# A change to a kernel

A Trainium2 kernel in raw Bass. Each change is traced through the code before it is run; then its result is given, and at the end why.

## The inputs

From the reference program:

~~~python
D_MODEL = 1024
BATCH = 1
SEQ = 512
DEPTH = 1
DEC_BATCH = 8
DEC_SEQ = 1
PAST_LEN = 4096
PAGE_SIZE = 128
D_MIX = D_MODEL
D_SSM = D_MIX // 2
D_GMLP = D_MIX - D_SSM
SSM_GROUP = 16
N_SSM_GROUPS = D_SSM // SSM_GROUP
SSM_STATE = 64
CHUNK = 128
N_GMLP_HEADS = 4
GMLP_HEAD = D_GMLP // N_GMLP_HEADS
N_EXPERT_GROUPS = 4
EXPERTS_PER_GROUP = 8
N_EXPERTS = N_EXPERT_GROUPS * EXPERTS_PER_GROUP
TOP_K_INNER = 2
D_EXPERT = D_MODEL // 2
D_IN = 2 * D_SSM + 2 * D_GMLP
EPS = 1e-6
DT_MIN = 1e-3
DT_MAX = 1e-1
kernel_name = 'hymba_s5_gmlp_hmoe_step'
~~~

The reference program's inputs, by name, type and shape:

~~~text
x_prompt: float32 [1, 512, 1024]
x_sample: float32 [8, 1, 1024]
state_ssm_re: float32 [1, 8, 32, 64]
state_ssm_im: float32 [1, 8, 32, 64]
norm1_g: float32 [1, 1024]
w_in: float32 [1, 1024, 2048]
lam_re: float32 [1, 32, 64]
lam_im: float32 [1, 32, 64]
log_dt: float32 [1, 32]
ssm_b_re: float32 [1, 32, 64, 16]
ssm_b_im: float32 [1, 32, 64, 16]
ssm_c_re: float32 [1, 32, 16, 64]
ssm_c_im: float32 [1, 32, 16, 64]
ssm_d: float32 [1, 32, 16]
gmlp_norm_g: float32 [1, 4, 128]
gmlp_w_s: float32 [1, 4, 128, 128]
gmlp_b_s: float32 [1, 4, 128]
out_norm_ssm_g: float32 [1, 512]
out_norm_gmlp_g: float32 [1, 512]
w_out: float32 [1, 1024, 1024]
norm2_g: float32 [1, 1024]
w_router_group: float32 [1, 1024, 4]
b_router_group: float32 [1, 4]
w_router_expert: float32 [1, 1024, 32]
b_router_expert: float32 [1, 32]
w_gate: float32 [1, 32, 1024, 512]
w_up: float32 [1, 32, 1024, 512]
w_down: float32 [1, 32, 512, 1024]
final_norm_g: float32 [1024]
~~~

## The kernel

This version passes the check below. Parts that the changes do not touch are left out, as marked.

~~~python
import itertools
import math
from contextlib import ExitStack
import concourse.bass as bass
from concourse import mybir
D = 1024
DS = 512
NP_, NS = 512, 8
NTOK = NP_ + NS
NT = 5
ROWS = [128, 128, 128, 128, NS]
KD = D // 128
NQ, NST = 16, 128
T = 4
NB = NP_ // T
# ... lines 16 to 18 left out
HALF = NTOK // 2
NH = 4
NG, EPG, NE = 4, 8, 32
DE = 512
C = 64
NX = 2 * NTOK // C
NSLOT, UNIT = 12, 4096
# ... lines 26 to 30 left out
EMPTY = 2048
ROW = DE + 4
# ... lines 33 to 39 left out
def build(nc, a, o):
    f32, i32, bf16 = mybir.dt.float32, mybir.dt.int32, mybir.dt.bfloat16
    ALU, ACT, AX = mybir.AluOpType, mybir.ActivationFunctionType, mybir.AxisListType
    ctx = ExitStack()
    with ctx:
        def sb(name, shape, dt=f32):
            return ctx.enter_context(nc.sbuf_tensor(name, shape, dt))
        def sem(name):
            return ctx.enter_context(nc.semaphore(name))
        x2_d = nc.dram_tensor("x2_d", (2 * NTOK, ROW), f32, kind="Internal").ap()
        y2_d = nc.dram_tensor("y2_d", (2 * NTOK, D), f32, kind="Internal").ap()
# ... lines 51 to 53 left out
        def cut(at, *shape):
            n = math.prod(shape)
            names = "abcde"[:len(shape)]
            return front_c[:, at:at + n].rearrange(f"p ({' '.join(names)}) -> p {' '.join(names)}",
                                                   **dict(zip(names, shape)))
# ... lines 59 to 70 left out
        U = at_word(7168, NQ, UC)
# ... lines 72 to 87 left out
        sT = at_word(22112, 4, NTOK)
# ... lines 89 to 98 left out
        rrow = at_word(46656, NTOK)
# ... lines 100 to 107 left out
        sigT = cut(0, 4, NTOK)
# ... lines 109 to 123 left out
        x2 = view(12288, NT, D)
        xg = at_word(45056, 2, ROW)
# ... lines 126 to 128 left out
        xgT = cut(2048, 2, KD, C)
        sg, hh = gated, gated
        gfb = at_word(4 * UNIT, D)
        y_kept = at_word(4 * UNIT + D, D)
        x2f = at_word(UNIT, 4, D)
        yin = at_word(2 * UNIT, 8, D)
        ident = sb("ident", [128, 128])
        tiny = sb("tiny", [128, 96])
        ss = tiny[:, 34:66].rearrange("p (a n) -> p a n", a=4)
        fx = tiny[:, 66:71]
        epsc = tiny[:, 71:72]
        halfpi = tiny[:, 72:73]
        half_ss, half_mean, second = (tiny[:, 74 + k:75 + k] for k in range(3))
        row_base = tiny[:, 77:78]
        root_of = tiny[:, 78:80]
        g2 = tiny[:, 84:92]
        st = at_word(LAST_SLOT, 64)
        def early(at, *shape):
# ... lines 147 to 151 left out
        LG = early(0, NT, 36)
# ... lines 153 to 156 left out
        entry = as_bf16(early(688, NT * 2 * NE)).rearrange("p (t j e w) -> p t j e w", t=NT, j=2, e=NE)
        pr = early(1008, 2, NE)
        tbl = small(0, NE, 2).bitcast(i32)
# ... lines 160 to 164 left out
        rs = small(116, 8, NT)
        m8 = small(156, NT, 8)
        rowid = small(196, NT, 2)
# ... lines 168 to 171 left out
        ex = early(1372, NT, NG + 1)
        row_oh = as_bf16(small(268, NT * C)).rearrange("p (t j c) -> p t j c", t=NT, j=2)
# ... lines 174 to 187 left out
        rank_at = early(1160, C)
        ids = cut(1792, 4, 2 * NE)
        ohb = as_bf16(at_word(46144, NT * 16)).rearrange("p (t e) -> p t e", t=NT)
# ... lines 191 to 196 left out
        picks = small(268, NP_ + 32)
        tokens = cut(0, NTOK)[64:128]
        x2_root = tiny[:, 0:20].rearrange("p (t w) -> p t w", w=4)
        of_last = early(1224, 2, NT, 2, 2)
        cw3 = as_bf16(early(1264, NT * 2 * 4)).rearrange("p (t j e w) -> p t j e w", t=NT, j=2, e=2)
# ... lines 202 to 207 stand in the diff
        psB = ctx.enter_context(nc.psum_tensor("psB", [128, 4, 512], f32))
        in_k = [sem(f"in_k{k}") for k in range(KD // 2)]
        x_in = [sem(f"x_in{u}") for u in range(2)]
        w_full = [sem(f"w_full{s}") for s in range(NSLOT)]
        pk_in, b_in, mid_in = map(sem, "pk_in b_in mid_in".split())
        st_out = sem("st_out")
        consts, ws_masked = sem("consts"), sem("ws_masked")
        dve_step, act_step, pool_step = sem("dve_step"), sem("act_step"), sem("pool_step")
        ms_rdy, xg_rdy, dt_rdy, ang_rdy, trig_rdy, rms_rdy, diag_rdy, rs_ps, hn_rdy = map(
            sem, "ms_rdy xg_rdy dt_rdy ang_rdy trig_rdy rms_rdy diag_rdy rs_ps hn_rdy".split())
        vb_ps, vbp_ps, vb_ev, z4_rdy, vbs_sum = map(
            sem, "vb_ps vbp_ps vb_ev z4_rdy vbs_sum".split())
        ptst_rdy, qt_rdy, turn_rdy, rot_rdy = map(sem, "ptst_rdy qt_rdy turn_rdy rot_rdy".split())
        xa_ps, ua_copied, ub_copied, pt_ps, pt_copied, m_ps, m_copied, v_ps, v_used = map(
# ... lines 222 to 231 stand in the diff
            sem, "n2sq n2rt rest_in x2T_ps x2T_ev lg_ps lg_ev wr_rdy rt_rdy".split())
        ex_in, ex_out, oh_rdy, pre_ps, tot_ps, slot_rdy, tbl_ps, tbl_rdy = map(
            sem, "ex_in ex_out oh_rdy pre_ps tot_ps slot_rdy tbl_ps tbl_rdy".split())
# ... lines 235 to 240 stand in the diff
        y_out = [sem(f"y_out{u}") for u in range(2)]
        xgT_ps, xgT_ev, gu_ps, sg_rdy, h_done, hT_ps, hT_ev, dn_ps, y_cp = map(
            sem, "xgT_ps xgT_ev gu_ps sg_rdy h_done hT_ps hT_ev dn_ps y_cp".split())
        y_in = [sem(f"y_in{t}") for t in range(NT)]
        x2_out, root_out, zero_out, tokens_rdy, cw3_rdy, cw_ps, picks_rdy, rest_out, y_last = map(
# ... lines 246 to 250 left out
        ORDER = (0, 4, 1, 2, 3)
        LAST_PS = [psA[:, 0:2, :], psA[:, 2:4, :], psB[:, 0:2, :], psA[:, 0:2, :], psB[:, 2, 0:D // 4]]
        ROW_SUMS = psB[:, 3, 0:1]
        IN_PSUM = (0, 3)
# ... lines 255 to 260 left out
        def place_of(e, j):
            q = UNITS.index((e, j))
# ... lines 263 to 268 stand in the diff
        def as4(s):
            return ring[s].rearrange("p (k n) -> p k n", k=4)
        def by_pair(ps):
# ... lines 272 to 275 left out
        def u_copy(ql, e, half):
            ps = (psA, psB)[half]
            src = ps[32 * ql:32 * ql + 32, :, 0:256].rearrange("p (m h) (b j) -> p j m h b", h=2, j=T)[:, 3 - e]
            dst = U[32 * e:32 * e + 32, :, NS:NS + NB].rearrange("p (x l) (h b) -> p l x h b", l=4, h=2)[:, ql, 2 * half:2 * half + 2]
            return dst, src
        U_SAMPLE = {3: 0, 0: NS + NB}
        def u_sample(ql, e, half):
            at, ps = U_SAMPLE[e], (psA, psB)[half]
            src = ps[32 * ql:32 * ql + 32, :, 256:256 + NS].rearrange("p (m h) n -> p h m n", h=2)[:, 1]
            dst = U[32 * e:32 * e + 32, :, at:at + NS].rearrange("p (x l) n -> p l x n", l=4)[:, ql, 2 * half:2 * half + 2]
# ... lines 286 to 292 stand in the diff
            if not isinstance(n, int) or n > 0:
                eng.wait_ge(y_out[u], n * 16)
        @block.sync
        def _(sp):
# ... lines 297 to 362 left out
            reuse_tile(3)
            sp.wait_ge(wo_used, 1)
# ... lines 365 to 381 stand in the diff
                s = q % NSLOT
                k0, k1 = PIECES[s][n]
                sp.dma_start(ring[s][:, 2 * DE * k0:2 * DE * k1],
                             (w_dn[e] if j == 2 else w_gu[2 * e + j])[:, 2 * DE * k0:2 * DE * k1]).then_inc(w_full[s], 16)
# ... lines 386 to 405 left out
            sp.dma_start(gfb, a["final_norm_g"].unsqueeze(0).to_broadcast([128, D])).then_inc(rest_in, 16)
            sp.wait_ge(gu_ps, NE - 2)
            sp.wait_ge(tokens_rdy, 3)
# ... lines 409 to 415 stand in the diff
            for t in range(2):
                residual(t)
            sp.wait_ge(rest_out, 2)
            for u in range(2):
                sp.wait_ge(y_out[u], 16 * (NE // 2 - 1))
            for t in range(4):
# ... lines 422 to 432 stand in the diff
            sp.wait_ge(f_out, 16 * 8)
        @block.scalar
        def _(act):
            A = nc.scalar.activation
            steps = [0]
            def link(ins):
                steps[0] += 1
                ins.then_inc(act_step, 1)
                act.wait_ge(act_step, steps[0])
# ... lines 442 to 498 left out
            r0, r1 = (rot[:, r].rearrange("p q b -> p (q b)") for r in range(2))
# ... lines 500 to 534 left out
            for m in range(4):
# ... lines 536 to 538 left out
                A(uT[:, m, :].rearrange("p (a n) -> p a n", a=2), psA[:, 2 * (m % 2):2 * (m % 2) + 2, 0:HALF], ACT.Gelu).then_inc(u_ev, 1)
# ... lines 540 to 542 left out
            def y_gelu(ql):
# ... lines 544 to 563 stand in the diff
                A(squared[n % 2][0:r], x2[0:r, t, :], ACT.Square, accum_out=ss[0:r, 0, t:t + 1]).then_inc(n2sq, 1)
                act.wait_ge(n2sq, n + 1)
                A(ss[0:r, 1, t:t + 1], ss[0:r, 0, t:t + 1], ACT.Sqrt, scale=1.0 / D, bias=epsc[0:r, :]).then_inc(n2rt, 1)
# ... lines 567 to 594 left out
            A(squared[0][:, 512:1024], x2[:, 3, 512:1024], ACT.Square, accum_out=ss[:, 0, 3:4]).then_inc(n2sq, 1)
            act.wait_ge(n2sq, NT + 1)
            act.wait_ge(rt_rdy, NT)
            A(ss[:, 1, 3:4], ss[:, 0, 3:4], ACT.Sqrt, scale=1.0 / D, bias=half_mean).then_inc(n2rt, 1)
# ... lines 599 to 605 stand in the diff
                    A(xsg[64:128], other[0:64, 1, :], ACT.Silu, scale=xxg[0:64, DE:DE + 1]).then_inc(xx_sg, 1)
                    act.wait_ge(xx_hT, x + 1)
                    A(xhT, other[:, 2, 0:256].rearrange("p (k c) -> p k c", k=4), ACT.Copy).then_inc(xx_hTev, 1)
                    act.wait_ge(xx_dn, x + 1)
                    A(xyst, other[:, 0, :], ACT.Copy).then_inc(xx_y, 1)
            def tile_step(s, i, u, before=True, ahead=None):
                ps, other = (psA, psB)[u], (psA, psB)[1 - u]
                x0 = act.value_load(xb[0:1, bass.ds(s, 1)], min_val=0, max_val=NX)
                x1 = act.value_load(xb[0:1, bass.ds(s + 1, 1)], min_val=0, max_val=NX)
                further(x0, x1, other)
                act.wait_ge(gu_ps, s + 1)
                A(sg[64:128, u, :], ps[0:64, 1, :], ACT.Silu, scale=root_of[0:64, u:u + 1]).then_inc(sg_rdy, 1)
                if before:
                    tail(s - 1, i, 1 - u, ahead)
            def tail(s, n_stored, u, ahead=None):
                ps = (psA, psB)[u]
# ... lines 622 to 636 left out
            x0, x1, x2_ = (act.value_load(xb[0:1, NE - 2 + k:NE - 1 + k], min_val=0, max_val=NX) for k in range(3))
# ... lines 638 to 674 left out
        def _(dve):
            V = nc.vector
            steps = [0]
            def link(ins):
                steps[0] += 1
                ins.then_inc(dve_step, 1)
                dve.wait_ge(dve_step, steps[0])
            def tt(out, x, y, op):
                return V.tensor_tensor(out, x, y, op)
# ... lines 684 to 862 left out
            def add_square(sq, ready, m):
# ... lines 864 to 867 left out
                else:
                    ins.then_inc(ready, 1)
            for m in range(4):
                dve.wait_ge(u_ev, m + 1)
                tt(uT[:, m, :], uT[:, m, :], sT[:, m, :], ALU.mult).then_inc(yb_rdy, 1)
# ... lines 873 to 879 stand in the diff
                V.scalar_tensor_tensor(mixB[:, m, :], uT[:, m, :], gab[:, 4 + m:5 + m], rrow, ALU.mult, ALU.mult).then_inc(mixb_rdy, 1)
            for ql in range(4):
                dve.wait_ge(y_ev, ql + 1)
# ... lines 883 to 885 left out
                ins = V.tensor_copy(mixA[32 * ql:32 * ql + 32, :, NP_:NTOK], yg[0:32, ql, :, 0:NS])
            link(ins)
            for m in range(4):
# ... lines 889 to 895 stand in the diff
                ins.then_inc(mixa_rdy, 1)
            dve.wait_ge(mixa_rdy, 4)
# ... lines 898 to 954 left out
            def place(n, t):
                r = ROWS[t]
                dve.wait_ge(pre_ps, (2, 2, 4, 4, 5)[n])
                before = psA[0:r, 1, 32 * n:32 * n + NE].unsqueeze(1).to_broadcast([r, 2, NE])
# ... lines 959 to 985 left out
            def add_half(h):
                dve.wait_ge(o_ps, NT + h)
                half = x2[:, 3, 512 * h:512 * h + 512]
                tt(half, own[3][:, h, :], half, ALU.add).then_inc(o_ev, 1)
            dve.wait_ge(x_in[1], X_ROWS[1] * 16)
            add_half(0)
            place(3, 2)
# ... lines 993 to 1000 stand in the diff
                high, row, less = (ids[:, k, 0:n] for k in range(3))
                link(V.tensor_scalar(high, hi, 16.0, row_base, ALU.mult, ALU.add))
                link(V.scalar_tensor_tensor(row, lo, 2.0, high, ALU.mult, ALU.add))
# ... lines 1004 to 1014 stand in the diff
            dve.wait_ge(tot_ps, 1)
            link(V.tensor_scalar(xt, psB[:, 2, 0:NE], 1.0 / C, -(C / 2 + 0.5) / C, ALU.mult, ALU.add))
            link(V.tensor_scalar(xt, xt, MAGIC, None, ALU.add))
# ... lines 1018 to 1023 stand in the diff
            link(V.tensor_reduce(W(Wq), over, AX.X, ALU.add))
            V.tensor_scalar(W(Wm), W(Wq), 0.5, None, ALU.is_lt)
            link(V.scalar_tensor_tensor(W(Wr), W(Wq), float(-C), W(Wp), ALU.mult, ALU.add))
# ... lines 1027 to 1044 left out
            def xT_copy(s, u):
                dve.wait_ge(xgT_ps, s + 1)
                V.tensor_copy(root_of[:, u:u + 1], xg[:, u, DE:DE + 1])
                turned_rows(xgT[:, u], (psA, psB)[u][:, 0, :]).then_inc(xgT_ev, 1)
# ... lines 1049 to 1052 left out
            def further(x0, x1, ps, other, turned=False):
                with dve.If(x0 < x1), dve.Fori(x0, x1) as x:
                    if not turned:
                        further_xT(x, ps)
                    dve.wait_ge(xx_sg, x + 1)
                    gated_by(xhh[0:64], xsg[64:128], other[64:128, 1, :], xxg[64:128, DE:DE + 1]).then_inc(xx_h, 1)
                    if turned:
                        with dve.If(x + 1 < x1):
                            further_xT(x + 1, ps)
            def tile_step(s, u, early=False):
                ps, other = (psA, psB)[u], (psA, psB)[1 - u]
                x0 = dve.value_load(xb[0:1, bass.ds(s, 1)], min_val=0, max_val=NX)
                x1 = dve.value_load(xb[0:1, bass.ds(s + 1, 1)], min_val=0, max_val=NX)
                further(x0, x1, ps, other)
                if early:
                    xT_copy(s + 1, 1 - u)
                dve.wait_ge(sg_rdy, s + 1)
# ... lines 1070 to 1079 stand in the diff
            link(V.tensor_scalar(R(3), ex[:, :, NG], 1.0, None, ALU.add))
            link(V.reciprocal(R(3), R(3)))
            link(tt(cw[:, 0, :], R(3), R(2), ALU.mult))
# ... lines 1083 to 1087 left out
            for k in range(3):
                link(V.tensor_copy(cw3[:, :, :, :, k], left))
                if k < 2:
# ... lines 1091 to 1097 stand in the diff
            dve.wait_ge(cw_ps, 1)
            V.tensor_copy(tok_cw[:, 0:2], tbl[0:C, NE - 2:NE, 0])
            link(V.tensor_reduce(tok_cw[:, 2:4], psB[0:C, 3, 0:8].rearrange("c (e w) -> c e w", e=2)[:, :, 0:3], AX.X, ALU.add))
# ... lines 1101 to 1115 left out
            x0, x1, x2_ = (dve.value_load(xb[0:1, NE - 2 + k:NE - 1 + k], min_val=0, max_val=NX) for k in range(3))
# ... lines 1117 to 1124 left out
            def add_rows(t):
                dve.wait_ge(y_in[t], 48 if t < 4 else 64 + 128)
                acc, rows, by = ((x2f[:, t, :], yin[:, 2 * t:2 * t + 2, :], cw[:, :, t]) if t < 4
# ... lines 1128 to 1159 left out
        def _(pool):
            G = nc.gpsimd
            steps = [0]
            def link(ins):
                steps[0] += 1
                ins.then_inc(pool_step, 1)
                pool.wait_ge(pool_step, steps[0])
            def tt(out, x, y, op):
                return G.tensor_tensor(out, x, y, op)
# ... lines 1169 to 1194 left out
            G.memset(zeros, 0.0).then_inc(consts, 1)
            pool.wait_ge(dec_used, 4)
            link(G.memset(trib, 1.0))
            G.memset(oneb, 1.0)
            G.affine_select(out=trib, in_=trib, compare_op=ALU.is_gt, fill=0.0, base=0,
# ... lines 1200 to 1220 stand in the diff
                                            in_=src, in_offset=None, bounds_check=4 * NTOK - 1, oob_is_err=False)
            def wait_before(signal, count):
# ... lines 1223 to 1230 stand in the diff
                gather(xg[:, u, :], ig[:, u:u + 1]).then_inc(xg_in[u], 16)
            def store(s, n_stored, u):
                stored(pool, n_stored, u)
                G.tensor_copy(isc[:, u:u + 1], tbl[:, bass.ds(s, 1), 1]).then_inc(is_rdy, 1)
# ... lines 1235 to 1237 left out
            def fetch_further(x):
# ... lines 1239 to 1243 left out
                gather(xxg, igx[:, 0:1]).then_inc(xx_in, 16)
            def further(x0, x1):
                with pool.If(x0 < x1), pool.Fori(x0, x1) as x:
                    wait_before(xx_y, x + 1)
                    scatter(xyst, igx[:, 1:2]).then_inc(xx_out, 16)
# ... lines 1249 to 1264 stand in the diff
            pool.wait_ge(tokens_rdy, 1)
            pool.wait_ge(xtbl_rdy, 1)
# ... lines 1267 to 1282 left out
            x0, x1, x2_ = (pool.value_load(xb[0:1, NE - 2 + k:NE - 1 + k], min_val=0, max_val=NX) for k in range(3))
# ... lines 1284 to 1292 left out
        def _(pe):
            def mm(out, lhsT, rhs, start, stop):
                return nc.tensor.matmul(out, lhsT, rhs, start=start, stop=stop, skip_group_check=True)
# ... lines 1296 to 1299 left out
            def keep_busy(n, out=psB[:, 1, 0:128]):
                for k in range(n):
                    mm(out, ident[:, :], ident[:, :], True, True)
# ... lines 1303 to 1391 left out
            def y_wave(ql):
# ... lines 1393 to 1396 left out
                if ql >= 2:
                    pe.wait_ge(y_ev, ql - 1)
                for m in range(4):
                    q = 4 * m + ql
                    out = by_pair(psB)[:, 4 * (ql % 2) + m, 0:YC]
                    mm(out, MT[:, q, :], U[:, q, 0:YC], True, False)
# ... lines 1403 to 1416 stand in the diff
            mix = [mixA, mixB]
            def out_half(t, j, halves=(0, 1)):
# ... lines 1419 to 1457 left out
            def count_before(n, t):
# ... lines 1459 to 1461 left out
                for m in range(n):
                    b = ORDER[m]
                    mm(out, oneb[0:ROWS[b], 0:r], ohb[0:ROWS[b], b, :], m == 0, False)
                mm(out, trib[0:r, 0:r], ohb[0:r, t, :], n == 0, True).then_inc(pre_ps, 1)
            pe.wait_ge(w_full[6], 32)
# ... lines 1467 to 1473 stand in the diff
            out_half(0, 0).then_inc(o_ps, 1)
            for k in range(4):
# ... lines 1476 to 1498 left out
            out_half(3, 0, (0,)).then_inc(o_ps, 1)
            pe.wait_ge(slot_rdy, 2)
            count_before(2, 1)
# ... lines 1502 to 1511 stand in the diff
            count_before(4, 3)
            for n in range(NT):
# ... lines 1514 to 1523 stand in the diff
                    r = ROWS[t]
                    for g in range(2):
                        ins = mm(psA[C * g:C * g + C, 3, 128:128 + 2 * (NX + 1)], row_oh[0:r, t, j, :],
                                 xentry[0:r, 2 * t + j].rearrange("p x w -> p (x w)"), n == 0, n == 2 * NT - 1)
                ins.then_inc(xtbl_ps, 1)
            def x_T(out, x):
# ... lines 1530 to 1539 stand in the diff
                    w = as8(unit)
                    mm(out[0:64], xT[:, k, :], w[:, 2 * (k % 4), :], k == 0, k == KD - 1)
                    ins = mm(out[64:128], xT[:, k, :], w[:, 2 * (k % 4) + 1, :], k == 0, k == KD - 1)
                    if k == 3 and half:
                        ins.then_inc(half, 1)
                    if k in (0, 1, 5) and half and e == 0:
                        ins.then_inc(gu_part, 1)
                return ins
# ... lines 1548 to 1551 left out
            def down(out, hT_, e):
                unit, count = place_of(e, 2)
# ... lines 1554 to 1558 left out
            def wait_before(signal, count):
                count = count if isinstance(count, int) else pe.to_reg(count)
                pe.wait_ge(slot_rdy, 1)
                pe.wait_ge(signal, count)
            def turn_further(x, ps):
                wait_before(xx_in, (x + 1) * 16)
# ... lines 1565 to 1572 stand in the diff
                    if n_h:
                        pe.wait_ge(h_done, n_h)
                    gate_up(other[:, 1, :], xxgT, e).then_inc(xx_gu, 1)
                    if n_xT:
                        keep_busy(8, ps[:, 2, 0:128])
                    wait_before(xx_h, x + 1)
                    h_T(other[:, 2, :], xhh[0:64]).then_inc(xx_hT, 1)
                    pe.wait_ge(xx_hTev, x + 1)
                    if n_xT:
                        pe.wait_ge(xgT_ev, n_xT)
                    down(other[:, 0, :], xhT, e).then_inc(xx_dn, 1)
                    if turned:
                        with pe.If(x + 1 < x1):
                            used_further(x + 1)
                            turn_further(x + 1, ps)
                    else:
                        used_further(x + 1)
            def turn_rows(s):
                wait_before(xg_in[s % 2], (s // 2 + 1) * 16)
# ... lines 1592 to 1603 stand in the diff
                    turn_rows(s + 1)
                x_next = bound(s + 2)
                if before:
# ... lines 1607 to 1627 stand in the diff
            pe.wait_ge(h_done, NE - 2)
            h_T(psB[:, 2, :], hh[0:64, 1, :]).then_inc(hT_ps, 1)
            turn_rows(NE - 1)
            pe.wait_ge(xgT_ev, NE - 1)
# ... lines 1632 to 1637 left out
            gate_up(psA[:, 1, :], xgT[:, 0], NE - 2).then_inc(gu_ps, 1)
            with pe.If(x0 < x1):
                used_further(x1)
            pe.wait_ge(xgT_ev, NE)
            further(x1, x2_, psB, psA, NE - 1, n_xT=NE, n_h=NE - 1)
# ... lines 1643 to 1649 stand in the diff
            h_T(psB[:, 2, :], hh[0:64, 1, :]).then_inc(hT_ps, 1)
            pe.wait_ge(hT_ev, NE)
            down(psB[:, 3, :], hT[:, 1], NE - 1).then_inc(dn_ps, 1)
            def kept(t, halves=(0, 1)):
# ... lines 1654 to 1660 stand in the diff
            def rest(t):
                pe.wait_ge(f_acc, t + 1)
                for h in range(2):
                    mm(LAST_PS[t][:, h, :], ident[:, :], x2f[:, t, 512 * h:512 * h + 512], True, False)
            rest(0)
# ... lines 1666 to 1672 stand in the diff
            pe.wait_ge(f_done, 1)
# ... lines 1674 to 1730 left out
~~~

## The check

Each version is built for the chip and then run in the instruction-level simulator with its race detector on. The run must end, and the outputs must be finite and agree with the reference within bounds. A version can fail by a data race, a semaphore race, a deadlock, NaN or inf, wrong values, a read of memory that it has not written, or a refusal by the build. The simulator fills memory that was never written with NaN and refuses most reads of bytes that still belong to an earlier tile.

## Change 1, to the kernel above

~~~diff
--- before.py
+++ after.py
@@ -202,6 +202,10 @@
         tok_cw = tiny[64:128, 92:96]
         WQ = D // 4
         xq, yq0, yq1, gfq = (at_word(4 * UNIT + 2 * D + WQ * k, WQ) for k in range(4))
+        first_row = tiny[:, 26:27].bitcast(i32)
+        first_ids = tiny[:, 27:30]
+        not_first = tiny[:, 30:31]
+        first_rows = cut(960, C)
         cwq, sumq, rootq, scaleq = tiny[:, 20:22], tiny[:, 22:23], tiny[:, 23:24], tiny[:, 24:25]
         same_row = early(1408, 32)
         psA = ctx.enter_context(nc.psum_tensor("psA", [128, 4, 512], f32))
@@ -222,10 +226,10 @@
             sem, "xa_ps ua_copied ub_copied pt_ps pt_copied m_ps m_copied v_ps v_used".split())
         ga_ps, sig_ev, gr, vbn, dec_rdy, dec_used, h_rdy, h0_rdy, hout_rdy = map(
             sem, "ga_ps sig_ev gr vbn dec_rdy dec_used h_rdy h0_rdy hout_rdy".split())
-        s_ps, s_ev, ub_ps, u_ev, yb_rdy, sqb_rdy, sumb_ps, rtb_rdy, mixb_rdy = map(
-            sem, "s_ps s_ev ub_ps u_ev yb_rdy sqb_rdy sumb_ps rtb_rdy mixb_rdy".split())
-        y_ps, y_ev, ya_rdy, sqa_rdy, suma_ps, rta_rdy, mixa_rdy = map(
-            sem, "y_ps y_ev ya_rdy sqa_rdy suma_ps rta_rdy mixa_rdy".split())
+        s_ps, s_ev, ub_ps, u_ev, yb_rdy, sqb_rdy, sum_ps, sum_rt, mixb_rdy = map(
+            sem, "s_ps s_ev ub_ps u_ev yb_rdy sqb_rdy sum_ps sum_rt mixb_rdy".split())
+        y_ps, y_ev, ya_rdy, sqa_rdy, mixa_rdy = map(
+            sem, "y_ps y_ev ya_rdy sqa_rdy mixa_rdy".split())
         o_ps, o_ev, o_sc = sem("o_ps"), sem("o_ev"), sem("o_sc")
         wo_used = sem("wo_used")
         n2sq, n2rt, rest_in, x2T_ps, x2T_ev, lg_ps, lg_ev, wr_rdy, rt_rdy = map(
@@ -235,6 +239,7 @@
         iota_rdy, vals_rdy, xslot_rdy, xtbl_ps, xtbl_rdy = map(
             sem, "iota_rdy vals_rdy xslot_rdy xtbl_ps xtbl_rdy".split())
         gu_half, ig_rdy, is_rdy, gu_part = map(sem, "gu_half ig_rdy is_rdy gu_part".split())
+        first_ps, first_rdy, last_out = map(sem, "first_ps first_rdy last_out".split())
         xx_ig, xx_in, xx_T, xx_Tev, xx_gu, xx_sg, xx_h, xx_hT, xx_hTev, xx_dn, xx_y, xx_out = map(
             sem, ("xx_ig xx_in xx_T xx_Tev xx_gu xx_sg xx_h xx_hT xx_hTev xx_dn xx_y xx_out").split())
         xg_in = [sem(f"xg_in{u}") for u in range(2)]
@@ -263,6 +268,7 @@
             before = PRIOR.get(q % NSLOT, 0) + (len(PIECES.get(q % NSLOT, (0,))) - 1 if q >= NSLOT else 0)
             return q % NSLOT, (q // NSLOT + 1 + before) * 16
         X_ROWS = [3, 2]
+        BASE = (0, 128, 256, 384 + NS, 384)
         IN_GROUP = [0, 1, 2, 2, 3, 3, 3, 3]
         def as8(s):
             return ring[s].rearrange("p (k n) -> p k n", k=KD)
@@ -286,7 +292,7 @@
             return dst, src
         own = {0: psA[:, 2:4, :], 1: psB[:, 0:2, :], 2: psB[:, 2:4, :], 3: psA[:, 2:4, :], 4: psA[:, 0:2, :]}
         def x2_rows(t):
-            return x2_d[256 * t:256 * t + 2 * ROWS[t], :].rearrange("(p h) n -> p h n", h=2)
+            return x2_d[2 * BASE[t]:2 * (BASE[t] + ROWS[t]), :].rearrange("(p h) n -> p h n", h=2)
         def halves(v):
             return v.rearrange("p (a n) -> p a n", a=2)
         def stored(eng, n, u):
@@ -365,17 +371,17 @@
             load(6)
             load_blocks(10, 1, 3)
             sp.wait_ge(o_ev, NT)
-            sp.dma_start(x2_rows(3)[:, 0, 0:DE], x2[:, 3, 0:DE]).then_inc(x2_out, 16)
+            sp.dma_start(x2_rows(3)[:, 0, 0:DE], x2[:, 3, 0:DE]).then_inc(last_out, 16)
             sp.wait_ge(o_ps, NT + 1)
             load_blocks(7, 0, 2)
             sp.wait_ge(o_ev, NT + 1)
-            sp.dma_start(x2_rows(3)[:, 1, 0:DE], x2[:, 3, DE:D]).then_inc(x2_out, 16)
+            sp.dma_start(x2_rows(3)[:, 1, 0:DE], x2[:, 3, DE:D]).then_inc(last_out, 16)
             sp.wait_ge(rt_rdy, NT + 1)
-            sp.dma_start(x2_rows(3)[:, :, DE:ROW], x2_root[:, 3:4, :].to_broadcast([128, 2, 4])).then_inc(root_out, 16)
+            sp.dma_start(x2_rows(3)[:, :, DE:ROW], x2_root[:, 3:4, :].to_broadcast([128, 2, 4])).then_inc(last_out, 16)
             load_blocks(7, 2, 4)
             load_blocks(10, 3, 4)
-            sp.wait_ge(x2_out, 16 * (NT + 1))
-            sp.wait_ge(xg_in[0], 16)
+            sp.wait_ge(last_out, 16 * 3)
+            sp.wait_ge(xgT_ps, 1)
             load_blocks(9, 3, 4)
             def load_piece(q, n):
                 e, j = UNITS[q]
@@ -409,7 +415,7 @@
             for k in range(4):
                 at = slice(32 * k, 32 * k + NS)
                 sp.dma_start(gfq[at], a["final_norm_g"][WQ * k:WQ * k + WQ].unsqueeze(0).to_broadcast([NS, WQ])).then_inc(rest_in, 16)
-                sp.dma_start(xq[at], x2_d[2 * NP_:2 * NTOK, WQ * (k % 2):WQ * (k % 2) + WQ].rearrange("(r h) n -> r h n", h=2)[:, k // 2]).then_inc(y_in[4], 16)
+                sp.dma_start(xq[at], x2_d[2 * BASE[4]:2 * (BASE[4] + NS), WQ * (k % 2):WQ * (k % 2) + WQ].rearrange("(r h) n -> r h n", h=2)[:, k // 2]).then_inc(y_in[4], 16)
             sp.wait_ge(rest_out, 1)
             def residual(t):
                 sp.dma_start(x2f[0:ROWS[t], t, :].rearrange("p (h n) -> p h n", h=2), x2_rows(t)[:, :, 0:DE]).then_inc(y_in[t], 16)
@@ -422,11 +428,11 @@
                 if t >= 2:
                     residual(t)
                 for c in range(2):
-                    r0 = c * NTOK + t * 128
+                    r0 = c * NTOK + BASE[t]
                     sp.dma_start(yin[0:ROWS[t], 2 * t + c, :], y2_d[r0:r0 + ROWS[t], :]).then_inc(y_in[t], 16)
             for q in range(4):
                 for c in range(2):
-                    sp.dma_start((yq0, yq1)[c][32 * q:32 * q + NS], y2_d[c * NTOK + NP_:c * NTOK + NTOK, WQ * q:WQ * q + WQ]).then_inc(y_in[4], 16)
+                    sp.dma_start((yq0, yq1)[c][32 * q:32 * q + NS], y2_d[c * NTOK + BASE[4]:c * NTOK + BASE[4] + NS, WQ * q:WQ * q + WQ]).then_inc(y_in[4], 16)
             for t in range(4):
                 sp.wait_ge(f_done, t + 1 if t < 3 else NT)
                 sp.dma_start(o[0][0, t * 128:(t + 1) * 128, :], x2f[:, t, :]).then_inc(f_out, 16)
@@ -544,20 +550,20 @@
                 act.wait_ge(y_ps, ql + 1)
                 bank = 2 * (ql % 2)
                 A(yg[:, ql], by_pair(psB)[:, 2 * bank:2 * bank + 4, 0:YC], ACT.Gelu).then_inc(y_ev, 1)
-            def root_of_sums(ready):
-                A(rrow.rearrange("p (a n) -> p a n", a=2), psA[:, 0:2, 0:HALF], ACT.Sqrt, scale=1.0 / DS, bias=epsc[:, :]).then_inc(ready, 1)
+            def root_of_sums():
+                A(rrow.rearrange("p (a n) -> p a n", a=2), psA[:, 0:2, 0:HALF], ACT.Sqrt, scale=1.0 / DS, bias=epsc[:, :]).then_inc(sum_rt, 1)
             y_gelu(0)
-            act.wait_ge(sumb_ps, 1)
+            act.wait_ge(sum_ps, 1)
             act.wait_ge(zero_out, 32)
-            root_of_sums(rtb_rdy)
+            root_of_sums()
             for ql in range(1, 4):
                 y_gelu(ql)
             for m in range(4):
                 act.wait_ge(ya_rdy, m + 1)
                 A(sigT[:, m, :], mixA[:, m, :], ACT.Square).then_inc(sqa_rdy, 1)
-            act.wait_ge(suma_ps, 1)
+            act.wait_ge(sum_ps, 2)
             act.wait_ge(mixb_rdy, 4)
-            root_of_sums(rta_rdy)
+            root_of_sums()
             def square(n, t):
                 r = ROWS[t]
                 act.wait_ge(o_ev, n + 1)
@@ -599,7 +605,7 @@
             act.wait_ge(ex_in, 1)
             A(ex[:, :, :], ex[:, :, :], ACT.Exp).then_inc(ex_out, 1)
             A(fx[:, 0:1], epsc[:, :], ACT.Silu)
-            act.wait_ge(xtbl_rdy, 1)
+            act.wait_ge(xslot_rdy, 1)
             def further(x0, x1, other):
                 with act.If(x0 < x1), act.Fori(x0, x1) as x:
                     act.wait_ge(xx_gu, x + 1)
@@ -873,7 +879,7 @@
                 if m >= 2:
                     add_square(sT, sqb_rdy, m - 1)
             add_square(sT, sqb_rdy, 3)
-            dve.wait_ge(rtb_rdy, 1)
+            dve.wait_ge(sum_rt, 1)
             link(V.reciprocal(rrow, rrow))
             dve.wait_ge(ub_ps, 4)
             for m in range(4):
@@ -889,7 +895,7 @@
                 tt(mixA[:, m, :], mixA[:, m, :], sigT[:, m, :], ALU.mult).then_inc(ya_rdy, 1)
             for m in range(1, 4):
                 add_square(sigT, sqa_rdy, m)
-            dve.wait_ge(rta_rdy, 1)
+            dve.wait_ge(sum_rt, 2)
             link(V.reciprocal(rrow, rrow))
             for m in range(4):
                 ins = V.scalar_tensor_tensor(mixA[:, m, :], mixA[:, m, :], gab[:, m:m + 1], rrow, ALU.mult, ALU.mult)
@@ -993,8 +999,19 @@
             dve.wait_ge(n2sq, NT)
             V.tensor_scalar(half_mean, half_ss, 1.0 / D, EPS, ALU.mult, ALU.add).then_inc(rt_rdy, 1)
             add_half(1)
+            dve.wait_ge(first_ps, 1)
+            high, row, less = (first_ids[:, k:k + 1] for k in range(3))
+            link(V.tensor_scalar(high, psA[:, 0, 0:1], 16.0, row_base, ALU.mult, ALU.add))
+            link(V.scalar_tensor_tensor(row, psA[:, 0, 1:2], 2.0, high, ALU.mult, ALU.add))
+            link(V.tensor_scalar(less, row, float(2 * NTOK), float(-2 * NTOK), ALU.is_ge, ALU.mult))
+            tt(first_row, less, row, ALU.add).then_inc(first_rdy, 1)
             root(4, 3)
             top_two(4, 3)
+            dve.wait_ge(oh_rdy, NT)
+            link(V.tensor_scalar(not_first, ohb[:, 3, 0:1], -4096.0, 4096.0, ALU.mult, ALU.add))
+            dve.wait_ge(pre_ps, 5)
+            V.scalar_tensor_tensor(first_rows, rank_at, not_first, psA[:, 1, 32 * 4:32 * 4 + 1].to_broadcast([128, C]),
+                                   ALU.add, ALU.is_equal).then_inc(first_rdy, 1)
             place(4, 3)
             def rows_of(out, ps, n):
                 hi, lo = (ps[:, 0:2 * n].rearrange("c (t w) -> c t w", w=2)[:, :, w] for w in range(2))
@@ -1004,11 +1021,6 @@
                 link(V.tensor_scalar(less, row, float(2 * NTOK), float(-2 * NTOK), ALU.is_ge, ALU.mult))
                 tt(out[:, :, 0], less, row, ALU.add).then_inc(tbl_rdy, 1)
                 return V.tensor_copy(out[:, :, 1], row)
-            dve.wait_ge(tbl_ps, 1)
-            rows_of(tbl, psA[:, 3, :], NE)
-            R = lambda j: rs[:, j, :]
-            tt(ex[:, :, 0:NG], LG[:, :, 0:NG], R(0).unsqueeze(2).to_broadcast([128, NT, NG]), ALU.subtract)
-            tt(ex[:, :, NG], m8[:, :, 1], m8[:, :, 0], ALU.subtract).then_inc(ex_in, 1)
             W = lambda ap: ap.rearrange("p t j -> p (t j)")
             xt, xs, d, one = (xrow[:, m, :] for m in range(4))
             V.memset(xb[0:1, 0:1], 0)
@@ -1018,6 +1030,19 @@
             link(V.tensor_scalar(xt, xt, -MAGIC, 0.0, ALU.add, ALU.max))
             link(V.tensor_tensor_scan(xs, one32, xt, 0.0, ALU.mult, ALU.add))
             V.tensor_copy(xb[0:1, 1:NE + 1], xs[0:1]).then_inc(xslot_rdy, 1)
+            def first_xT_copy(h, ready):
+                tt(xgT[:, 0, 4 * h:4 * h + 4, :], psA[:, 2 * h, 0:4 * C].rearrange("p (j c) -> p j c", c=C),
+                   g2[:, 4 * h:4 * h + 4].unsqueeze(2).to_broadcast([128, 4, C]), ALU.mult).then_inc(ready, 1)
+            dve.wait_ge(first_ps, 2)
+            first_xT_copy(0, first_rdy)
+            dve.wait_ge(tbl_ps, 1)
+            rows_of(tbl, psA[:, 3, :], NE)
+            dve.wait_ge(xgT_ps, 1)
+            tt(root_of[:, 0:1], xg[:, 0, DE:DE + 1], psB[:, 0, 0:1], ALU.add)
+            first_xT_copy(1, xgT_ev)
+            R = lambda j: rs[:, j, :]
+            tt(ex[:, :, 0:NG], LG[:, :, 0:NG], R(0).unsqueeze(2).to_broadcast([128, NT, NG]), ALU.subtract)
+            tt(ex[:, :, NG], m8[:, :, 1], m8[:, :, 0], ALU.subtract).then_inc(ex_in, 1)
             link(tt(d, xs, xt, ALU.subtract))
             over = xprod.rearrange("p a e -> p (a e)")[:, 0:2 * NT * 8].rearrange("p (a k) -> p a k", k=8)
             link(tt(over, W(Wp).unsqueeze(2).to_broadcast([128, 2 * NT, 8]), thr.unsqueeze(1).to_broadcast([128, 2 * NT, 8]), ALU.is_ge))
@@ -1070,10 +1095,10 @@
                 gated_by(hh[0:64, u, :], sg[64:128, u, :], ps[64:128, 1, :], root_of[64:128, u:u + 1]).then_inc(h_done, 1)
                 if not early:
                     xT_copy(s + 1, 1 - u)
-            xT_copy(0, 0)
             dve.wait_ge(xtbl_ps, 1)
             rows_of(tblx, psA[:, 3, 128:512], NX + 1).then_inc(xtbl_rdy, 1)
             dve.wait_ge(xtbl_rdy, 1)
+            tile_step(0, 0, early=True)
             dve.wait_ge(ex_out, 1)
             link(V.tensor_reduce(R(1), ex[:, :, 0:NG], AX.X, ALU.add))
             link(V.reciprocal(R(2), R(1)))
@@ -1091,7 +1116,6 @@
                     link(V.tensor_copy(part, cw3[:, :, :, :, k]))
                     link(tt(left, left, part, ALU.subtract))
             V.memset(cw3[:, :, :, :, 3], 0.0).then_inc(cw3_rdy, 1)
-            tile_step(0, 0, early=True)
             tile_step(1, 1)
             dve.wait_ge(zero_out, 32)
             dve.wait_ge(tokens_rdy, 1)
@@ -1200,21 +1224,24 @@
                             pattern=[[1, 128]], channel_multiplier=-1)
             G.iota(iot, [[1, C]], base=0, channel_multiplier=0, allow_small_or_imprecise_dtypes=True).then_inc(iota_rdy, 1)
             pool.wait_ge(st_out, 16 * 5)
-            pool.wait_ge(rta_rdy, 1)
+            pool.wait_ge(sum_rt, 2)
             at = rank_at.rearrange("p (g k i) -> p g k i", g=2, k=16)
             G.iota(at[:, :, :, 0], [[32, 2], [1, 16]], base=0, channel_multiplier=0, allow_small_or_imprecise_dtypes=True)
             G.iota(at[:, :, :, 1], [[32, 2], [-1, 16]], base=31, channel_multiplier=0, allow_small_or_imprecise_dtypes=True)
             for j in range(2):
-                ins = G.iota(rowid[:, :, j], [[128, NT]], base=j * NTOK - EMPTY, channel_multiplier=1,
-                             allow_small_or_imprecise_dtypes=True)
+                for t, (step, count) in ((0, (128, 3)), (3, (BASE[4] - BASE[3], 2))):
+                    ins = G.iota(rowid[:, t:t + count, j], [[step, count]], base=j * NTOK - EMPTY + BASE[t], channel_multiplier=1,
+                                 allow_small_or_imprecise_dtypes=True)
             ins.then_inc(vals_rdy, 1)
-            pool.wait_ge(x2_out, 16 * (NT + 1))
-            pool.wait_ge(root_out, 16 * NT)
-            pool.wait_ge(tbl_rdy, 1)
-            def gather(dst, rows_ap):
-                return G.indirect_dma_start(out=dst, out_offset=None, in_=x2_d[:, :],
+            pool.wait_ge(o_ps, NT + 1)
+            link(G.memset(xg[:, 0, :], 0.0))
+            pool.wait_ge(x2_out, 16 * (NT - 1))
+            pool.wait_ge(root_out, 16 * (NT - 1))
+            pool.wait_ge(first_rdy, 1)
+            def gather(dst, rows_ap, count=2 * NTOK):
+                return G.indirect_dma_start(out=dst, out_offset=None, in_=x2_d[0:count, :],
                                             in_offset=bass.IndirectOffsetOnAxis(ap=rows_ap, axis=0),
-                                            bounds_check=2 * NTOK - 1, oob_is_err=False)
+                                            bounds_check=count - 1, oob_is_err=False)
             def scatter(src, rows_ap):
                 return G.indirect_dma_start(out=y2_d.rearrange("t (h n) -> (t h) n", h=2),
                                             out_offset=bass.IndirectOffsetOnAxis(ap=rows_ap, axis=0),
@@ -1223,8 +1250,8 @@
                 count = count if isinstance(count, int) else pool.to_reg(count)
                 pool.wait_ge(tbl_rdy, 1)
                 pool.wait_ge(signal, count)
-            def fetch_first(s):
-                gather(xg[:, s, :], tbl[:, s, 0:1]).then_inc(xg_in[s], 16)
+            def fetch_first(s, rows, *count):
+                gather(xg[:, s, :], rows, *count).then_inc(xg_in[s], 16)
             def fetch(s, u):
                 G.tensor_copy(ig[:, u:u + 1], tbl[:, bass.ds(s, 1), 0]).then_inc(ig_rdy, 1)
                 wait_before(ig_rdy, s - 1)
@@ -1249,16 +1276,21 @@
                     with pool.If(x + 1 < x1):
                         fetch_further(x + 1)
             def tile_step(s, i, u, before=True):
-                pool.wait_ge(xgT_ev, s + 1)
-                fetch(s + 2, u)
+                if before:
+                    pool.wait_ge(xgT_ev, s + 1)
+                    fetch(s + 2, u)
                 x0, x1, x_next = (pool.value_load(xb[0:1, bass.ds(s + k, 1)], min_val=0, max_val=NX) for k in range(3))
                 further(x0, x1)
                 with pool.If(x1 < x_next):
                     fetch_further(x1)
                 if before:
                     store(s - 1, i, 1 - u)
-            fetch_first(0)
-            fetch_first(1)
+            fetch_first(0, first_row, 2 * BASE[3])
+            pool.wait_ge(tbl_rdy, 1)
+            pool.wait_ge(last_out, 16 * 3)
+            fetch_first(1, tbl[:, 1, 0:1])
+            pool.wait_ge(xgT_ev, 1)
+            fetch(2, 0)
             pool.wait_ge(lg_ps, NT)
             G.iota(tokens, [[2, NTOK]], base=0, channel_multiplier=0, allow_small_or_imprecise_dtypes=True).then_inc(tokens_rdy, 1)
             pool.wait_ge(zero_out, 32)
@@ -1403,14 +1435,14 @@
                     mm(out, QT[:, q, 0, 32:160], H[:, 0, q, 0:YC], False, False)
                     ins = mm(out, QT[:, q, 1, 32:160], H[:, 1, q, 0:YC], False, True)
                 ins.then_inc(y_ps, 1)
-            def sums(sq, ready, done):
+            def sums(sq, ready):
                 pe.wait_ge(ready, 5)
                 for j in range(2):
                     ins = mm(psA[:, j, 0:HALF], ones_m, sq[:, 0, HALF * j:HALF * j + HALF], True, True)
-                ins.then_inc(done, 1)
+                ins.then_inc(sum_ps, 1)
             y_wave(0)
             pe.wait_ge(u_ev, 4)
-            sums(sT, sqb_rdy, sumb_ps)
+            sums(sT, sqb_rdy)
             for ql in range(1, 4):
                 y_wave(ql)
             wo = [as4(7), as4(6)]
@@ -1467,7 +1499,7 @@
             out_half(0, 1)
             pe.wait_ge(y_ev, 3)
             out_half(1, 1)
-            sums(sigT, sqa_rdy, suma_ps)
+            sums(sigT, sqa_rdy)
             pe.wait_ge(y_ev, 4)
             out_half(2, 1)
             pe.wait_ge(w_full[7], 48)
@@ -1502,10 +1534,17 @@
             count_before(3, 2)
             out_half(3, 0, (1,)).then_inc(o_ps, 1)
             turn_half(0)
+            pe.wait_ge(slot_rdy, 4)
+            for n, t in enumerate(ORDER[0:4]):
+                r = ROWS[t]
+                for j in range(2):
+                    for g in range(2):
+                        ins = mm(psA[C * g:C * g + C, 0, 0:2], row_oh[0:r, t, j, :], entry[0:r, t, j, 0, :],
+                                 n == 0 and j == 0, n == NT - 2 and j == 1)
+            ins.then_inc(first_ps, 1)
             turn_half(1)
             logits_half(0)
             logits_half(1)
-            pe.wait_ge(slot_rdy, 4)
             for n, t in enumerate(ORDER[0:4]):
                 table_rows(t, n == 0, False)
             keep_busy(6)
@@ -1514,10 +1553,21 @@
                 r = ROWS[n]
                 ins = mm(psB[:, 2, 0:NE], oneb[0:r, :], ohb[0:r, n, :], n == 0, n == NT - 1)
             ins.then_inc(tot_ps, 1)
-            keep_busy(2)
+            def first_rows_of(h):
+                for j in range(4):
+                    ins = mm(psA[:, 2 * h, C * j:C * j + C], x2[:, 3, DE * h + 128 * j:DE * h + 128 * j + 128], first_rows, False, True)
+                return ins
+            pe.wait_ge(xg_in[0], 16)
+            for j in range(4):
+                for h in range(2):
+                    mm(psA[:, 2 * h, C * j:C * j + C], xg[:, 0, 128 * j:128 * j + 128], ident[:, C * h:C * h + C], j == 0, False)
+            pe.wait_ge(first_rdy, 2)
+            first_rows_of(0).then_inc(first_ps, 1)
             pe.wait_ge(slot_rdy, NT)
             table_rows(3, False, True)
-            pe.wait_ge(tbl_rdy, 1)
+            for g in range(2):
+                mm(psB[C * g:C * g + C, 0, 0:4], first_rows, x2_root[:, 3, :], True, True)
+            first_rows_of(1).then_inc(xgT_ps, 1)
             def further_table():
                 pe.wait_ge(xslot_rdy, 2)
                 for n, (t, j) in enumerate(itertools.product(range(NT), range(2))):
@@ -1530,10 +1580,10 @@
                 for j in range(4):
                     ins = tr(out[:, 128 * j:128 * j + 128], x[:, 128 * j:128 * j + 128])
                 return ins
-            def gate_up(out, xT, e, half=None, halfway=None):
+            def gate_up(out, xT, e, half=None, between={}):
                 for k in range(KD):
-                    if k == 4 and halfway:
-                        halfway()
+                    if k in between:
+                        between[k]()
                     unit, count = place_of(e, k // 4)
                     if k % 4 == 0:
                         pe.wait_ge(w_full[unit], count)
@@ -1565,8 +1615,12 @@
                 x_T(ps[:, 0, :], xxg).then_inc(xx_T, 1)
             def used_further(n):
                 wait_before(xx_y, n)
-            def further(x0, x1, ps, other, e, n_xT=0, n_h=0, turned=False):
-                with pe.If(x0 < x1), pe.Fori(x0, x1) as x:
+            def further(x0, x1, ps, other, e, n_xT=0, n_h=0, turned=False, ahead=None):
+                with ExitStack() as inside:
+                    inside.enter_context(pe.If(x0 < x1))
+                    if ahead:
+                        ahead()
+                    x = inside.enter_context(pe.Fori(x0, x1))
                     if not turned:
                         turn_further(x, ps)
                     pe.wait_ge(xx_Tev, x + 1)
@@ -1592,12 +1646,17 @@
                 x_T((psA, psB)[s % 2][:, 0, :], xg[:, s % 2, :]).then_inc(xgT_ps, 1)
             def bound(k):
                 return pe.value_load(xb[0:1, k:k + 1], min_val=0, max_val=NX)
-            def tile_step(s, x0, x1, before=True, halfway=None):
+            def tile_step(s, x0, x1, before=True, between={}, ahead=None):
                 u = s % 2
                 ps, other = (psA, psB)[u], (psA, psB)[1 - u]
-                pe.wait_ge(xgT_ev, s + 1)
-                further(x0, x1, ps, other, s, n_h=s)
-                gate_up(ps[:, 1, :], xgT[:, u], s, half=gu_half, halfway=halfway).then_inc(gu_ps, 1)
+                if s:
+                    pe.wait_ge(xgT_ev, s + 1)
+                else:
+                    pe.wait_ge(first_rdy, 3)
+                further(x0, x1, ps, other, s, n_h=s, ahead=ahead)
+                gate_up(ps[:, 1, :], xgT[:, u], s, half=gu_half, between=between).then_inc(gu_ps, 1)
+                if not before:
+                    turn_rows(s + 1)
                 if before:
                     wait_before(h_done, s)
                     h_T(other[:, 2, :], hh[0:64, 1 - u, :]).then_inc(hT_ps, 1)
@@ -1607,21 +1666,16 @@
                     pe.wait_ge(hT_ev, s)
                     down(other[:, 3, :], hT[:, 1 - u], s - 1).then_inc(dn_ps, 1)
                 return x1, x_next
-            keep_busy(8)
             pe.wait_ge(xslot_rdy, 1)
-            x0, x1 = bound(0), bound(1)
-            keep_busy(5)
-            pe.wait_ge(xg_in[0], 16)
-            x_T(psA[:, 0, :], xg[:, 0, :]).then_inc(xgT_ps, 1)
-            further_table()
-            x0, x1 = tile_step(0, x0, x1, before=False, halfway=lambda: turn_rows(1))
+            x0, x1 = tile_step(0, 0, bound(1), before=False, ahead=further_table,
+                               between={4: lambda: pe.wait_ge(xgT_ev, 1), 6: further_table})
             def last_weights():
                 pe.wait_ge(cw3_rdy, 1)
                 for n, (t, j) in enumerate(itertools.product(range(NT), range(2))):
                     r = ROWS[t]
                     ins = mm(psB[0:C, 3, 0:8], row_oh[0:r, t, j, :], cw3[0:r, t, j].rearrange("p e w -> p (e w)"), n == 0, n == 2 * NT - 1)
                 ins.then_inc(cw_ps, 1)
-            x0, x1 = tile_step(1, x0, x1, halfway=last_weights)
+            x0, x1 = tile_step(1, x0, x1, between={6: last_weights})
             pe.wait_ge(picks_rdy, 1)
             for s in range(2, NE - 2):
                 x0, x1 = tile_step(s, x0, x1)
@@ -1643,7 +1697,7 @@
             def turn_h():
                 pe.wait_ge(h_done, NE - 1)
                 h_T(psA[:, 2, :], hh[0:64, 0, :]).then_inc(hT_ps, 1)
-            gate_up(psB[:, 1, :], xgT[:, 1], NE - 1, halfway=turn_h).then_inc(gu_ps, 1)
+            gate_up(psB[:, 1, :], xgT[:, 1], NE - 1, between={4: turn_h}).then_inc(gu_ps, 1)
             pe.wait_ge(hT_ev, NE - 1)
             down(psA[:, 3, :], hT[:, 0], NE - 2).then_inc(dn_ps, 1)
             pe.wait_ge(h_done, NE)
@@ -1654,7 +1708,7 @@
                 for h in halves:
                     if t == 0:
                         pe.wait_ge(y_last, 3 + h)
-                    ins = mm(LAST_PS[t][:, h, :], picks[:, 128 * t:128 * t + 128], y_kept[:, 512 * h:512 * h + 512], t not in IN_PSUM, True)
+                    ins = mm(LAST_PS[t][:, h, :], picks[:, BASE[t]:BASE[t] + 128], y_kept[:, 512 * h:512 * h + 512], t not in IN_PSUM, True)
                 ins.then_inc(f_ps, 1)
             pe.wait_ge(tokens_rdy, 2)
             pe.wait_ge(picks_rdy, 2)
@@ -1666,7 +1720,7 @@
             pe.wait_ge(y_last, 2)
             kept(0)
             for q in range(4):
-                ins = mm(LAST_PS[4][32 * q:32 * q + 32], picks[:, NP_:NP_ + 32], y_kept[:, WQ * q:WQ * q + WQ], True, True)
+                ins = mm(LAST_PS[4][32 * q:32 * q + 32], picks[:, BASE[4]:BASE[4] + 32], y_kept[:, WQ * q:WQ * q + WQ], True, True)
             ins.then_inc(f_ps, 1)
             kept(1)
             kept(2)
~~~

### Trace

1. Hunks in order.
- New names: `first_row`, `first_ids`, `not_first` (tiny words 26 to 30) and `first_rows` (cut 960, 64 words).
- Semaphores: the sum pairs merge into `sum_ps` and `sum_rt`; `first_ps`, `first_rdy`, `last_out` are new.
- `BASE` renumbers tokens: tile 4 at 384, tile 3 at 392. It enters `x2_rows`, `xq`, the `yin`, `yq0` and `yq1` loads, `rowid` and the `picks` slices.
- SP: tile 3 stores count on `last_out`; a wait on `xgT_ps` replaces the one on `xg_in[0]`.
- ACT: merged sums; `xslot_rdy` replaces `xtbl_rdy`.
- DVE: first row ids, `first_rows`, split first copy, `tot_ps` work before the table, `tile_step(0)` before the weights.
- Pool: memset of `xg[:, 0]`, a gather limited to 784 rows, `fetch(2, 0)` moved out.
- PE: an early table of expert 0 in psA bank 0, expert 0's transposes in psA banks 0 and 2, tile 3's roots in psB bank 0, `between` hooks, `ahead`.

2. Merged sums. PE increments `sum_ps` to 1 after `sums(sT, ...)` and to 2 after `sums(sigT, ...)`. ACT waits 1, then 2, and raises `sum_rt` to 1 and 2. DVE waits 1 and 2, Pool waits 2. One engine makes each pair of increments, so every threshold has one meaning.

3. Do the token numbers agree everywhere? `rowid` for t 0..2 has bases 0, 128, 256. For t 3, 4 the step is 384 - 392 = -8, giving 392 and 384. `x2_rows(3)` is rows 784..1039 and `x2_rows(4)` is 768..783. The y loads use `c * NTOK + BASE[t]`; kept tile 3 uses picks 392..519. For tile 4 `picks[:, 384:416]` contains 8 wanted columns and 24 of tile 3's, so rows 8..31 of each 32-row group receive extra finite sums. Only NS rows per group are loaded from y and x, and in this matmul one output row does not feed another. The numbering agrees.

4. Row ids of the first tile. PE waits `slot_rdy` 4, which `place(3, 2)` supplies after `pre_ps` 4 from `count_before(3, 2)`, issued before that wait. For each g the start flag stands only at n = 0, j = 0, and the two g write partitions 0-63 and 64-127, distinct quadrants, so one start does not clear the other's bits. DVE reads `psA[:, 0, 0:1]` and `0:2`, multiplies by 16 and 2 and writes int32. A slot owned by tile 3 has no entry in these four tiles, so it gets the same out-of-range id as an empty slot, well over 783, and the gather skips it. Real ids are at most 2 * 391 + 1 = 783, inside `x2_d[0:784]`.

5. Does the gather overlap tile 3's stores? Those write rows 784 and up; the gather's operand ends at 783. Pool waits `x2_out` 64 and `root_out` 64: four other tiles, one increment of 16 each, as the old totals (NT + 1 with two for tile 3, and NT with one) imply. The second fetch has the whole table and waits `last_out` 48, all three stores. Disjoint for the first, ordered for the second.

6. Skipped rows of `xg[:, 0]`: `link(G.memset(...))` waits for its own completion before the DMA is issued, so they are zero. The memset waits `o_ps` NT + 1 = 6, which is the `(1,)` half of tile 3, the last output matmul: `add_half(0)` waits 5 and `add_half(1)` waits 6. It now runs before ACT's last square. Whether `squared` shares words 45056..45571 is in left-out lines; nothing printed shows that.

7. Is tile 3 added correctly? `not_first` is 0 for expert 0 and 4096 otherwise; `rank_at + not_first == before` selects one column per token with rank under 64. `pre_ps` 5 orders the PSUM read, with one PSUM tensor input. PE computes `xg.T @ ident[:, C*h:...]` into column block j of bank 2h, then adds `x2[:, 3, DE*h+128*j...].T @ first_rows`. That is k = 4h + j, and the copy scales by `g2[:, 4h + j]`. Only j = 0 starts, clearing each bank once; later blocks overwrite on clear bits and the tile 3 matmuls accumulate. The sums are right.

8. Bank 0 reuse: the id read ends before `first_rdy` 1, which precedes the gather and so `xg_in[0]`; PE waits that before overwriting. `turn_half(1)` and `logits_half` run nearer to the id read, and their banks are left out, so that neighbour stays unread here. Tile 3's output in bank 2 was read by `add_half(0)`, ahead of `first_rdy` 1.

9. Roots: `psB[:, 0, 0:4]` from both g covers all 128 partitions. DVE adds column 0 to `xg[:, 0, DE]`, zero for tile 3 slots. DVE waits `xgT_ps` 1, after PE's `xg_in[0]`. PE next writes psB bank 0 in `turn_rows(1)`, after `xgT_ev` 1 at k = 4, which the later `first_xT_copy(1)` raises. Any further-tile `down` into that bank needs `xx_Tev`, also later on DVE.

10. Cycles at the start. DVE reaches `first_ps` 2 after `first_rdy` 2, `place`, and the totals; PE has issued `tot_ps` before waiting `xg_in[0]`. Of the new semaphores, Pool's gather waits only `first_rdy` 1. DVE's `tbl_ps` wait needs `slot_rdy` 5, already raised. SP stores tile 3 without waiting for PE's `xgT_ps`, and only then waits it. No ring closes.

11. First step on PE: `first_rdy` 3 covers k 0..3, `xgT_ev` 1 covers k 4..7. Bank psA 1 is written after `first_rdy` 3, past DVE's `place` reads. With no further tiles, `further_table` runs at k = 6, needing `xslot_rdy` 2, which DVE raises after `ex_in`. DVE waits `xtbl_ps` 1, then does `xT_copy(1, 1)` on `xgT_ps` 2, raised by `turn_rows(1)` after the gate. Pool's fetch 1 waits only `tbl_rdy` and `last_out`.

12. With further tiles, does `ahead` duplicate the table? Yes: `further_table` runs in the If and again at k = 6, so `xtbl_ps` reaches 2. DVE's read of the first result precedes its own `further`, which PE must meet through `xx_Tev` before k = 6. The second write is ordered and unread; the one wait is for 1. Redundant, harmless.

13. Step 1: `last_weights` at k = 6 waits `cw3_rdy`, which DVE reaches after `tile_step(0)`; that needs `sg_rdy` 1 and `xgT_ps` 2, both from PE's step 0. DVE's `tile_step(1, 1)` follows. Pool's `fetch(2, 0)` gives `ig_rdy` 1 = s - 1 and `xg_in[0]` 32, what `turn_rows(2)` waits. It overwrites `xg[:, 0]` after `xgT_ev` 1, past both readers.

14. SP's dropped `x2_out` wait: tile 3's x2 source is overwritten by later weights only after SP's `last_out` 48, all three of its stores, and `xgT_ps` 1. That also protects PE's direct reads of `x2[:, 3]`. ACT reads only `xb` early, complete at `xslot_rdy` 1. `row_oh` rewrites remain behind `tbl_ps`; whether `xrow` shares words with `ids`, which `rows_of` now fills while `xt` and `xs` are live, is left out.

15. Nothing printed yields a fault. The riskiest new access is Pool's early memset and partial gather into `xg[:, 0]`, closed by `pool.wait_ge(o_ps, NT + 1)` and the slice `x2_d[0:count, :]`. Residual doubt lies in hidden aliases (`squared`, `xrow`, `turn_half` banks), where a data race would come first. The forecast is a pass.

Verdict before the run: it passes the check (chance of passing: 71 in 100).

### Result

The version passed the check. It also gave the right result on a Trainium2 chip.

## Why change 1 passed

A near version failed with a data race:

~~~text
PsumBankConflict: PSUM bank conflict (core 0): DVE READ(psA) and the earlier PE WRITE(psA) both use PSUM bank 0, partitions 0-31, and nothing orders them: the earlier instruction is PE instruction #666 and engine DVE is only synchronized with PE instructions through #656.
Prior Instruction I-3937 :  PE Matmult out=[dt.float32@psA_set+448:[[2048, 128], [1, 64]]] in=[dt.float32@front_c_set+960:[[3072, 128], [1, 64]], dt.float32@mem_set+40832:[[53392, 128], [1, 128]]] start_tensor_calc=False stop_tensor_calc=True tile_size=(128, 128) tile_position=(0, 0)  update:S[xgT_ps]++1
[cut]
~~~

From that version to this one (the hunks that bear on the fault; 10 others are left out):

~~~diff
--- before.py
+++ after.py
@@ -1031,5 +1032,5 @@
             V.tensor_copy(xb[0:1, 1:NE + 1], xs[0:1]).then_inc(xslot_rdy, 1)
             def first_xT_copy(h, ready):
-                tt(xgT[:, 0, 4 * h:4 * h + 4, :], psA[:, 0, :].rearrange("p (j h c) -> p h j c", h=2, c=C)[:, h],
+                tt(xgT[:, 0, 4 * h:4 * h + 4, :], psA[:, 2 * h, 0:4 * C].rearrange("p (j c) -> p j c", c=C),
                    g2[:, 4 * h:4 * h + 4].unsqueeze(2).to_broadcast([128, 4, C]), ALU.mult).then_inc(ready, 1)
             dve.wait_ge(first_ps, 2)
@@ -1554,9 +1556,10 @@
             def first_rows_of(h):
                 for j in range(4):
-                    ins = mm(psA[:, 0, 128 * j + C * h:128 * j + C * h + C], x2[:, 3, DE * h + 128 * j:DE * h + 128 * j + 128], first_rows, False, True)
+                    ins = mm(psA[:, 2 * h, C * j:C * j + C], x2[:, 3, DE * h + 128 * j:DE * h + 128 * j + 128], first_rows, False, True)
                 return ins
             pe.wait_ge(xg_in[0], 16)
             for j in range(4):
-                mm(psA[:, 0, 128 * j:128 * j + 128], xg[:, 0, 128 * j:128 * j + 128], ident[:, :], True, False)
+                for h in range(2):
+                    mm(psA[:, 2 * h, C * j:C * j + C], xg[:, 0, 128 * j:128 * j + 128], ident[:, C * h:C * h + C], j == 0, False)
             pe.wait_ge(first_rdy, 2)
             first_rows_of(0).then_inc(first_ps, 1)
~~~

The easiest place to break is `first_xT_copy(0, first_rdy)`. It waits only `first_ps` 2, and PE goes straight on to `table_rows(3, False, True)`, the root matmuls and `first_rows_of(1)` without waiting for that copy. What keeps the two apart is the bank: `first_rows_of` writes `psA[:, 2 * h, C * j:C * j + C]` and the copy reads `psA[:, 2 * h, 0:4 * C]`, so half 0 is in bank 0 and half 1 in bank 2.

The near version kept both halves in bank 0, interleaved: `psA[:, 0, 128 * j + C * h:...]`. Its message names a PE write at psA+448, which is 128 * 3 + 64, so j = 3, h = 1, the matmul that raises `xgT_ps`. DVE is synchronised only through PE #656, and the write is #666. The DVE reader is not printed; it is likely `first_xT_copy(0, ...)`. The columns were disjoint, yet the bank was shared.

The rule comes from the message, and the Trainium skill's PSUM page agrees: two engines in one bank and quadrant collide even at disjoint columns.

The trace in hindsight. The forecast was right. Two details are false: step 4 gives the second slice as `0:2`, where the code reads `psA[:, 0, 1:2]`, and step 13 takes `sg_rdy` 1 from PE, though ACT raises it after PE's `gu_ps` 1. Step 7 comes closest to the deciding fact: it places the halves in "column block j of bank 2h", and step 11 has `first_rdy` 3 guard only the start of the gate. Neither asks whether DVE may read half 0 while PE writes half 1, so the main risk is closed by an observed layout, not by a test; step 15 ranks the memset and gather above it. Step 5 does close the gather against tile 3's stores. Steps 6, 8 and 14 left `squared`, the `turn_half` banks and `xrow` to left-out lines; the pass shows no conflict the checker could see there.

To carry over. When a matmul result is split so that VectorE copies one half while TensorE still writes the other, check that the halves lie in different PSUM banks (or quadrants), because disjoint columns of one bank still conflict.
